# Two-layer encoder with recurrent and state-space mixers, attention, and feed-forward blocks

A Trainium2 kernel in Tile, and a series of changes to it. Each change is traced through the code, then its result is given.

The kernel runs 256 rows of width 2048 through `mixer0`, `ffn(0)`, `mixer1` and `ffn(1)`. Each weight unit is loaded on the sync queue into a `raw` tile, by `stream` after the first four, ScalarE and VectorE split it into `hi` and `lo` tiles, and `mm_chunk` accumulates three matmuls per weight tile and row half into two PSUM tiles of tag `mm`. `pre_norm` transposes and splits the activations into tiles of tag `S`, and `out_norm` normalises the result and adds the residual. Constants sit in the single-buffer pool `cst`, and most small loads go out on the scalar and GpSimd queues. The scheduler derives all data waits and slot waits from the recorded tile accesses, while `issue_after` only adds an order between instructions on one engine.

## The inputs

The reference program's inputs, by name, type and shape:

~~~text
x: float32 [1, 256, 2048]
norm_g: float32 [2, 4, 2048]
w_in_ab: float32 [1, 2048, 6096]
rwkv_mu: float32 [1, 3520]
rwkv_w0: float32 [1, 1024]
rwkv_w2: float32 [1, 96, 1024]
rwkv_a0: float32 [1, 1024]
rwkv_a2: float32 [1, 96, 1024]
rwkv_g2: float32 [1, 256, 1024]
rwkv_k_k: float32 [1, 1024]
rwkv_k_a: float32 [1, 1024]
rwkv_r_k: float32 [1, 16, 64]
rwkv_ln_w: float32 [1, 1024]
rwkv_ln_b: float32 [1, 1024]
ssm_conv_w: float32 [1, 4, 1536]
ssm_conv_b: float32 [1, 1536]
ssm_dt_bias: float32 [1, 16]
ssm_A_log: float32 [1, 16]
ssm_D: float32 [1, 16]
ssm_norm_w: float32 [1, 1024]
w_out_ab: float32 [1, 2048, 2048]
w_qkv: float32 [1, 2048, 6144]
attn_rel_bias: float32 [1, 16, 320]
w_out_c: float32 [1, 2048, 2048]
ffn_w_gate: float32 [2, 2048, 5632]
ffn_w_up: float32 [2, 2048, 5632]
ffn_w_down: float32 [2, 5632, 2048]
~~~

## The kernel

This version passes the check below. Parts that the changes do not touch are left out, as marked.

~~~python
import math
from contextlib import ExitStack
import numpy as np
import concourse.bass as bass
import concourse.tile as tile
from concourse import mybir
from concourse._compat import with_exitstack
F32 = mybir.dt.float32
F32R = mybir.dt.float32r
AF = mybir.ActivationFunctionType
ALU = mybir.AluOpType
AX = mybir.AxisListType
PSUM = bass.MemoryType.PSUM
P = 128
T = 256
D = 2048
KT = D // P
DFF = 5632
NFF = DFF // 512
EPS = 1e-6
PRI_STREAM = 4000
PRI_NORM = 8000
PRI_EVAC = 9000
HEAD, TAIL = 8, 6
PRI_FIRST = 100000
LN_EPS = 64e-5
CW = math.exp(-0.5)
C_ID, C_BLK, C_AA, C_SCAN, C_TRI, C_GT = 0, 128, 256, 384, 640, 768
NCONST = 896
_PF = {}
# ... lines 31 to 37 left out
NPF = _n
N_MU = 28
R_DTB, R_ALOG, R_D, R_G = 0, 16, 32, 48
NROW = 48 + 4 * D
def _consts():
    c = np.zeros((P, NCONST), np.float32)
    i = np.arange(P)
    c[:, C_ID:C_ID + 128] = np.eye(P)
    c[:, C_BLK:C_BLK + 128] = (i[:, None] // 64) == (i[None, :] // 64)
    ii, tt = i[:, None] % 64, i[None, :] % 64
    c[:, C_AA:C_AA + 128] = np.where(i[None, :] < 64, ii < tt, ii <= tt)
    c[:, C_SCAN:C_SCAN + 256] = (np.arange(256) % 64 != 0)[None, :]
    c[:, C_TRI:C_TRI + 128] = i[:, None] <= i[None, :]
    c[:, C_GT:C_GT + 128] = i[:, None] > i[None, :]
    return c
def _units(w):
    k, n = w.shape
    return np.ascontiguousarray(w.reshape(k // 256, 2, P, n // 512, 512).transpose(3, 0, 2, 1, 4))
def _lay_out(x, norm_g, w_in_ab, rwkv_mu, rwkv_w0, rwkv_w2, rwkv_a0, rwkv_a2, rwkv_g2, rwkv_k_k,
# ... lines 57 to 63 left out
    for hf in range(2):
        for base in (1024, 0, 2048):
            pieces.append(w[:, base + 512 * hf:base + 512 * hf + 512])
    pieces += [w[:, 5568:6080], w[:, 4544:5568], w[:, 3520:4544]]
    arr["w_in"] = _units(np.concatenate(pieces, axis=1))
    arr["w_oab"] = _units(w_out_ab[0])
    q, k, v = (w_qkv[0][:, i * D:(i + 1) * D].reshape(D, 4, 512) for i in range(3))
    arr["w_qkv"] = _units(np.stack([q, k, v], axis=2).reshape(D, 3 * D))
    arr["w_oc"] = _units(w_out_c[0])
    for l in range(2):
# ... lines 74 to 76 left out
        arr[f"w_dn{l}"] = _units(ffn_w_down[l])
    pf = np.zeros((P, NPF), np.float32)
    def put(name, vec):
        vec = vec.reshape(-1, P).T
        pf[:, _PF[name]:_PF[name] + vec.shape[1]] = vec
    mu = rwkv_mu[0]
    pf[:96, _PF["mu_wc"]] = mu[3072:3168]
    pf[:96, _PF["mu_ac"]] = mu[3168:3264]
    put("mu_gc", mu[3264:3520])
    put("mu_r", mu[0:1024])
# ... lines 87 to 97 left out
    cw = ssm_conv_w[0][:, order]
    pf[:, _PF["conv_w"]:_PF["conv_w"] + 48] = cw.reshape(4, 12, P).transpose(2, 1, 0).reshape(P, 48)
    put("conv_b", ssm_conv_b[0][order])
    put("g00", norm_g[0, 0])
    put("g02", norm_g[0, 2])
    put("g10", norm_g[1, 0])
    put("g12", norm_g[1, 2])
    arr["pf"] = pf
    arr["rows"] = np.concatenate([ssm_dt_bias[0], ssm_A_log[0], ssm_D[0], norm_g[0, 1], norm_g[0, 3],
                                  norm_g[1, 1], norm_g[1, 3]])[None, :].astype(np.float32)
    arr["w2"] = np.ascontiguousarray(rwkv_w2[0])
    arr["a2"] = np.ascontiguousarray(rwkv_a2[0])
    arr["g2"] = np.ascontiguousarray(rwkv_g2[0].reshape(2, P, 2, 512).transpose(2, 1, 0, 3))
    qp = np.arange(P)[:, None]
# ... lines 112 to 119 left out
    arr["bias"] = np.ascontiguousarray(bias.reshape(4, 4, P, 384).transpose(0, 2, 1, 3))
    arr["cst"] = _consts()
    return arr
@with_exitstack
def encoder_body(ctx: ExitStack, tc: tile.TileContext, A):
    nc = tc.nc
    act, dve, pool, pe = nc.scalar, nc.vector, nc.gpsimd, nc.tensor
    inv = dve
    cst = ctx.enter_context(tc.tile_pool(name="cst", bufs=1))
    wpool = ctx.enter_context(tc.tile_pool(name="wpool", bufs=5))
    ring = [wpool]
    turn = [0]
    S = ctx.enter_context(tc.tile_pool(name="S", bufs=12))
    sm = ctx.enter_context(tc.tile_pool(name="sm", bufs=2))
    pad_sm = sm.tile([P, 16], F32, tag="pad", name="pad_sm", bufs=1)
    pmm = ctx.enter_context(tc.tile_pool(name="pmm", bufs=4, space=PSUM))
    pra = ctx.enter_context(tc.tile_pool(name="pra", bufs=2, space=PSUM))
    psa = ctx.enter_context(tc.tile_pool(name="psa", bufs=2, space=PSUM))
    out_dst = A["out"].rearrange("(t p) (n j) -> p n t j", p=P, j=512)
    x_src = A["x"].rearrange("(t p) (n j) -> p n t j", p=P, j=512)
    def load_x(pool_, tag):
        tiles = []
        for n in range(4):
            t = pool_.tile([P, 2, 512], F32, tag=tag, name=f"x_{tag}_{n}")
            act.dma_start(t, x_src[:, n])
            tiles.append(t)
        return tiles
    warm = S.tile([P, 256], F32, tag="S", name="warm")
    pool.memset(warm, 0.5)
    cc = cst.tile([P, NCONST], F32, name="cc")
    pf = cst.tile([P, NPF], F32, name="pf")
    x_in = [S.tile([P, 2, 512], F32, tag="S", name=f"x_in_{n}") for n in range(4)]
    first = []
    evacs = []
    with tc.high_priority(offset=PRI_FIRST):
        nc.sync.dma_start(cc[:, 0:128], A["cst"][:, 0:128])
        act.dma_start(pf, A["pf"])
        last = None
        for kind, n in (("x", 0), ("w", 0), ("w", 1), ("x", 1), ("w", 2), ("w", 3), ("x", 2), ("x", 3)):
            with tc.issue_after(last.ins) if last is not None else ExitStack():
                if kind == "x":
                    last = nc.sync.dma_start(x_in[n], x_src[:, n])
                else:
                    raw = wpool.tile([P, 2, 512], F32, tag="raw", name=f"raw_first_{n}", bufs=4)
                    last = nc.sync.dma_start(raw, A["w_in"][0, n])
                    first.append(raw)
        tick = cst.tile([P, 1], F32, name="tick")
        gate = pool.tensor_copy(tick, x_in[2][:, 1, 511:512])
        ps = psa.tile([P, 512], F32, tag="sa", name="warm_ps")
        for i in range(6):
            pe.matmul(ps[:, 0:256], lhsT=warm[:, 0:128], rhs=warm, start=True, stop=True)
    ident = cc[:, C_ID:C_ID + 128]
    blk = cc[:, C_BLK:C_BLK + 128]
    mask_aa = cc[:, C_AA:C_AA + 128]
    scan_m = cc[:, C_SCAN:C_SCAN + 256]
    tri = cc[:, C_TRI:C_TRI + 128]
    gt = cc[:, C_GT:C_GT + 128]
    def col(name, i=0, rows=P):
        return pf[:rows, _PF[name] + i:_PF[name] + i + 1]
    rows = cst.tile([P, 48], F32, name="rows")
    act.dma_start(rows, A["rows"][0:1, 0:48].partition_broadcast(P))
    om = cst.tile([P, N_MU], F32, name="om")
    dve.tensor_scalar(om, pf[:, 0:N_MU], -1.0, 1.0, op0=ALU.mult, op1=ALU.add)
    hw0 = cst.tile([P, 16], F32, name="hw0")
    dve.tensor_scalar(hw0, pf[:, _PF["w0"]:_PF["w0"] + 16], 0.5, None, op0=ALU.mult)
    hka = cst.tile([P, 8], F32, name="hka")
    dve.tensor_scalar(hka, pf[:, _PF["k_a"]:_PF["k_a"] + 8], 0.5, None, op0=ALU.mult)
    oka = cst.tile([P, 8], F32, name="oka")
    dve.tensor_scalar(oka, hka, -1.0, 1.0, op0=ALU.mult, op1=ALU.add)
    ncw = cst.tile([P, 1], F32, name="ncw")
    pool.memset(ncw, -0.5 * CW)
    hcv = cst.tile([P, 60], F32, name="hcv")
    dve.tensor_scalar(hcv, pf[:, _PF["conv_w"]:_PF["conv_w"] + 60], 0.5, None, op0=ALU.mult)
    def stream(wname, n, nk):
        src = A[wname]
        for u in range(nk // 2):
            with tc.high_priority(offset=PRI_STREAM):
                if first:
                    raw = first.pop(0)
                else:
                    raw = wpool.tile([P, 2, 512], F32, tag="raw", name=f"raw_{wname}_{n}_{u}", bufs=4)
                    nc.sync.dma_start(raw, src[n, u])
                pair = []
                for h in range(2):
                    wp = ring[turn[0] % len(ring)]
                    turn[0] += 1
                    hi = wp.tile([P, 512], F32R, tag="hi", name=f"hi_{wname}_{n}_{u}_{h}")
                    lo = wp.tile([P, 512], F32R, tag="lo", name=f"lo_{wname}_{n}_{u}_{h}")
                    with tc.issue_after(evacs[u].ins) if wname == "w_in" and n == 0 else ExitStack():
                        act.copy(hi, raw[:, h, :])
                    dve.tensor_tensor(lo, raw[:, h, :], hi.bitcast(F32), op=ALU.subtract)
                    pair.append((hi, lo))
            yield from pair
    def mm_chunk(wname, n, st, width=512, head=0, tail=0):
        nk = 4 * len(st)
        ps = [pmm.tile([P, 512], F32, tag="mm", name=f"mm_{wname}_{n}_{t}") for t in range(2)]
        held = []
        for kt, (hi, lo) in enumerate(stream(wname, n, nk)):
            held.append((kt, hi, lo))
            if head - 1 <= kt < nk - tail or kt == nk - 1:
                for t in range(2):
                    for k_, h_, l_ in held:
                        sh, sl = st[k_ // 4]
                        xh = sh[:, k_ % 4, t * P:(t + 1) * P]
                        xl = sl[:, k_ % 4, t * P:(t + 1) * P]
                        o = ps[t][:, :width]
                        pe.matmul(o, lhsT=xh, rhs=h_[:, :width], start=k_ == 0, stop=False)
                        pe.matmul(o, lhsT=xh, rhs=l_[:, :width], start=False, stop=False)
                        pe.matmul(o, lhsT=xl, rhs=h_[:, :width], start=False, stop=k_ == nk - 1)
                held = []
        return ps
    def rsqrt_mean(ssum, n, eps, tag, shape):
        v = sm.tile(shape, F32, tag="rs_" + tag, name="rs_" + tag)
        dve.tensor_scalar(v, ssum, 1.0 / n, eps, op0=ALU.mult, op1=ALU.add)
        act.activation(v, v, AF.Sqrt)
        dve.reciprocal(v, v)
        return v
    def split_evac(ps, sh, sl, kts, g):
        for i, kt in enumerate(kts):
            gc = g(kt)
            last = act.activation(sh[:, kt % 4, :], ps[:, i, :], AF.Copy, scale=gc)
            dve.scalar_tensor_tensor(sl[:, kt % 4, :], ps[:, i, :], gc, sh[:, kt % 4, :].bitcast(F32),
                                     op0=ALU.mult, op1=ALU.subtract)
        return last
    def pre_norm(xt, gname, tag):
        st = [(S.tile([P, 4, T], F32R, tag="S", name=f"sh_{tag}_{n}"),
               S.tile([P, 4, T], F32R, tag="S", name=f"sl_{tag}_{n}")) for n in range(4)]
        evacs.clear()
        split = 0 if tag == "in" else 2
        for t in range(2):
            for n in range(split):
                sh, sl = st[n]
                with tc.high_priority(offset=PRI_EVAC):
                    ps = psa.tile([P, 4, P], F32, tag="sa", name=f"ph_{tag}_{n}_{t}")
                    for i in range(4):
                        pe.transpose(ps[:, i, :], xt[n][:, t, i * P:(i + 1) * P], ident)
                    for i in range(4):
                        gc = col(gname, 4 * n + i)
                        xh = sh[:, i, t * P:(t + 1) * P]
                        last = act.activation(xh, ps[:, i, :], AF.Copy, scale=gc)
                        dve.scalar_tensor_tensor(sl[:, i, t * P:(t + 1) * P], ps[:, i, :], gc, xh.bitcast(F32),
                                                 op0=ALU.mult, op1=ALU.subtract)
        for n in range(split, 4):
            sh, sl = st[n]
            with tc.high_priority(offset=PRI_NORM):
                for hh in range(2):
                    ps = psa.tile([P, 2, T], F32, tag="sa", name=f"pn_{tag}_{n}_{hh}")
                    for t in range(2):
                        for i in range(2):
                            c0 = (2 * hh + i) * P
                            pe.transpose(ps[:, i, t * P:(t + 1) * P], xt[n][:, t, c0:c0 + P], ident)
                    last = split_evac(ps, sh, sl, [4 * n + 2 * hh, 4 * n + 2 * hh + 1], lambda kt: col(gname, kt))
                    evacs.append(last)
        ssq = sm.tile([P, 2, 4], F32, tag="ssq", name=f"ssq_{tag}")
        for n in range(4):
            for t in range(2):
                junk = sm.tile([P, 512], mybir.dt.bfloat16, tag="junk", name=f"junk_{tag}_{n}_{t}", bufs=1)
                with tc.issue_after(last.ins):
                    act.activation(junk, xt[n][:, t, :], AF.Square, accum_out=ssq[:, t, n:n + 1])
        ssum = sm.tile([P, 2], F32, tag="ssum", name=f"ssum_{tag}")
        dve.tensor_reduce(ssum, ssq, axis=AX.X, op=ALU.add)
        return st, rsqrt_mean(ssum, D, EPS, "pre", [P, 2])
    def out_norm(wname, st, grow, xres, tag, last=False):
        ssq = sm.tile([P, 2, 4], F32, tag="ssq", name=f"ssq_{tag}")
        part = sm.tile([P, 2], F32, tag="part", name=f"part_{tag}")
        rs = sm.tile([P, 2], F32, tag="rs_post", name=f"rs_{tag}")
        mg = []
        for n in range(4):
            gb = sm.tile([P, 512], F32, tag="gb", name=f"gb_{tag}_{n}", bufs=1)
            r0 = R_G + grow * D + n * 512
            with tc.issue_after(gate.ins):
                pool.dma_start(gb, A["rows"][0:1, r0:r0 + 512].partition_broadcast(P))
            ps = mm_chunk(wname, n, st, tail=TAIL if n == 3 else 0)
            m = S.tile([P, 2, 512], F32, tag="S", name=f"m_{tag}_{n}")
            mg.append(m)
            with tc.high_priority(offset=PRI_NORM):
                for t in range(2):
                    junk = sm.tile([P, 512], mybir.dt.bfloat16, tag="junk", name=f"junk_{tag}_{n}_{t}", bufs=1)
                    act.activation(junk, ps[t], AF.Square, accum_out=ssq[:, t, n:n + 1])
                    if n == 3:
                        act.activation(rs[:, t:t + 1], ssq[:, t, 3:4], AF.Sqrt, scale=1.0 / D, bias=part[:, t:t + 1])
                        dve.tensor_tensor(m[:, t, :], ps[t], gb, op=ALU.mult)
                        dve.reciprocal(rs[:, t:t + 1], rs[:, t:t + 1])
                        for j in range(4):
                            dve.scalar_tensor_tensor(mg[j][:, t, :], mg[j][:, t, :], rs[:, t:t + 1], xres[j][:, t, :],
                                                     op0=ALU.mult, op1=ALU.add)
                            if last:
                                nc.sync.dma_start(out_dst[:, j, t], mg[j][:, t, :])
                    else:
                        dve.tensor_tensor(m[:, t, :], ps[t], gb, op=ALU.mult)
                if n == 0:
                    d = sm.tile([P, 1], F32, tag="pre", name=f"pre_{tag}")
                    act.activation(d, ssq[:, 0, 0:1], AF.Sqrt)
                if n == 2:
                    dve.tensor_reduce(part, ssq[:, :, 0:3], axis=AX.X, op=ALU.add)
                    dve.tensor_scalar(part, part, 1.0 / D, EPS, op0=ALU.mult, op1=ALU.add)
        return mg
    def ffn(l, xt):
        st, rs = pre_norm(xt, f"g{l}2", f"f{l}")
        with ExitStack() as mx:
            hp = mx.enter_context(tc.tile_pool(name=f"ff{l}", bufs=2 * NFF, reuse_waits="tile"))
            hid = []
            for j in range(NFF):
                pg = mm_chunk(f"w_gu{l}", 2 * j, st, head=HEAD if j == 0 else 0)
                sg = hp.tile([P, 2, 512], F32, tag="sg", name=f"sg_{l}_{j}", bufs=2)
                for t in range(2):
# ... lines 326 to 330 left out
                sh = hp.tile([P, 4, T], F32R, tag="hid", name=f"hh_{l}_{j}")
                sl = hp.tile([P, 4, T], F32R, tag="hid", name=f"hl_{l}_{j}")
                for hh in range(2):
                    ps = psa.tile([P, 2, T], F32, tag="sa", name=f"ht_{l}_{j}_{hh}")
                    for i in range(2):
                        for t in range(2):
                            c0 = (2 * hh + i) * P
                            pe.transpose(ps[:, i, t * P:(t + 1) * P], sg[:, t, c0:c0 + P], ident)
                    act.copy(sh[:, 2 * hh:2 * hh + 2, :], ps)
                    dve.tensor_tensor(sl[:, 2 * hh:2 * hh + 2, :], ps, sh[:, 2 * hh:2 * hh + 2, :].bitcast(F32),
                                      op=ALU.subtract)
                hid.append((sh, sl))
            return out_norm(f"w_dn{l}", hid, 2 * l + 1, xt, f"fo{l}", last=l == 1)
    def mixer0(xt):
        st, rs = pre_norm(xt, "g00", "in")
        with tc.issue_after(evacs[5].ins):
            act.dma_start(cc[:, 128:NCONST], A["cst"][:, 128:NCONST])
        hrs = sm.tile([P, 2], F32, tag="hrs", name="hrs")
        dve.tensor_scalar(hrs, rs, 0.5, None, op0=ALU.mult)
        with ExitStack() as mx:
            R = mx.enter_context(tc.tile_pool(name="R", bufs=9, reuse_waits="tile"))
            R1 = mx.enter_context(tc.tile_pool(name="R1", bufs=1, reuse_waits="tile"))
            R2 = mx.enter_context(tc.tile_pool(name="R2", bufs=2, reuse_waits="tile"))
            M = mx.enter_context(tc.tile_pool(name="M", bufs=4, reuse_waits="tile"))
            def r4(name, dt=F32, shape=(P, 4, T)):
                return R.tile(list(shape), dt, tag="r4", name=name)
            def m4(name, shape):
                return M.tile(list(shape), F32, tag="m4", name=name)
            def proj(n, width=512):
                ps = mm_chunk("w_in", n, st, width)
                tm = R2.tile([P, 2, 512], F32, tag="tm", name=f"tm_{n}")
                for t in range(2):
                    act.activation(tm[:, t, :width], ps[t][:, :width], AF.Copy, scale=rs[:, t:t + 1])
                return tm
            def tr2(tm, c0s, width=P, name=""):
                ps = psa.tile([P, 2, T], F32, tag="sa", name=f"tr_{name}")
                for i, c0 in enumerate(c0s):
                    for t in range(2):
                        pe.transpose(ps[:width, i, t * P:(t + 1) * P], tm[:, t, c0:c0 + width], ident)
                return ps
            def shift_mix(ps, out, mi, n=P):
                act.activation(out, ps, AF.Copy, scale=om[:n, mi:mi + 1])
                dve.scalar_tensor_tensor(out[:, 1:T], ps[:, 0:T - 1], pf[:n, mi:mi + 1], out[:, 1:T],
                                         op0=ALU.mult, op1=ALU.add)
            tm0 = proj(0, 464)
            wa = R1.tile([96, 2, T], F32, tag="wa", name="wa")
# ... lines 377 to 380 left out
            sg = R1.tile([P, 2, T], F32, tag="sgc", name="sgc")
# ... lines 382 to 386 left out
            dt = R1.tile([P, 2, 16], F32, tag="dt", name="dt")
            adt = R1.tile([P, 2, 16], F32, tag="adt", name="adt")
            e1 = sm.tile([P, 2, 16], F32, tag="e1", name="e1")
            e2 = sm.tile([P, 2, 16], F32, tag="e2", name="e2")
            e3 = sm.tile([P, 2, 16], F32, tag="e3", name="e3")
            nA = sm.tile([P, 16], F32, tag="nA", name="nA")
            def rowbc(r0):
                return rows[:, None, r0:r0 + 16].broadcast_to([P, 2, 16])
            dve.tensor_tensor(dt, tm0[:, :, 448:464], rowbc(R_DTB), op=ALU.add)
            dve.tensor_scalar(e1, dt, -1.0, None, op0=ALU.mult)
# ... lines 397 to 406 left out
            dve.scalar_tensor_tensor(dt, dt, 0.0, e3, op0=ALU.max, op1=ALU.add)
            act.activation(nA, rows[:, R_ALOG:R_ALOG + 16], AF.Exp)
            dve.tensor_scalar(nA, nA, -1.0, None, op0=ALU.mult)
            dve.tensor_tensor(adt, dt, nA[:, None, :].broadcast_to([P, 2, 16]), op=ALU.mult)
            def c64(ap):
                return ap.rearrange("p q (c t) -> p (q c) t", t=64)
            yst = []
            def rwkv_half(hf):
                f0 = 4 * hf
                w2 = R1.tile([96, 2, 512], F32, tag="wg", name=f"w2_{hf}")
                with tc.issue_after(gate.ins):
                    pool.dma_start(w2[:, 0, :], A["w2"][:, hf * 512:(hf + 1) * 512])
                    pool.dma_start(w2[:, 1, :], A["a2"][:, hf * 512:(hf + 1) * 512])
                k = r4(f"k{hf}")
                r = r4(f"r{hf}")
                bkv = R1.tile([P, 16, 192], F32, tag="bkv", name=f"bkv{hf}")
                for which in range(3):
                    tm = proj(1 + 3 * hf + which)
                    for q2 in range(2):
                        ps = tr2(tm, [256 * q2, 256 * q2 + 128], P, f"{which}{hf}{q2}")
                        for i in range(2):
# ... lines 428 to 430 left out
                            elif which == 1:
                                shift_mix(ps[:, i, :], r[:, q, :], _PF["mu_r"] + f0 + q)
                            else:
                                mi = _PF["mu_v"] + f0 + q
                                mu = pf[:, mi:mi + 1]
                                vo = bkv[:, 4 * q:4 * q + 4, 128:192]
                                act.activation(vo, ps[:, i, :].rearrange("p (c t) -> p c t", t=64), AF.Copy,
# ... lines 438 to 443 left out
                    if which == 0:
                        lw = r4(f"lw{hf}")
                        a = r4(f"a{hf}")
                        for wi, dst in ((0, lw), (1, a)):
                            for q2 in range(2):
                                ps = pra.tile([P, 2, T], F32, tag="ra", name=f"lo{hf}{wi}{q2}")
                                for i in range(2):
                                    q = 2 * q2 + i
                                    pe.matmul(ps[:, i, :], lhsT=w2[:, wi, q * P:(q + 1) * P], rhs=wa[:, wi, :],
                                              start=True, stop=True)
                                for i in range(2):
# ... lines 455 to 460 left out
                        for q in range(4):
                            dve.tensor_tensor_scan(c[:, q, :], scan_m, lw[:, q, :], 0.0, op0=ALU.mult, op1=ALU.add)
                        dve.tensor_tensor(lw, c, lw, op=ALU.subtract)
                        kk = r4(f"kk{hf}")
                        for q in range(4):
                            act.activation(kk[:, q, :], k[:, q, :], AF.Square, scale=col("k_k", f0 + q))
                        for q2 in range(2):
                            ps = pra.tile([P, 2, T], F32, tag="ra", name=f"ss{hf}{q2}")
# ... lines 469 to 476 left out
                        wt = R2.tile([P, 16], F32, tag="wt", name=f"wt{hf}")
# ... lines 478 to 492 left out
                    elif which == 1:
# ... lines 494 to 499 left out
                        AA = R1.tile([P, 32, 128], F32, tag="AA", name=f"AA{hf}")
                        for ch in range(4):
                            pss = [pra.tile([P, 4, 128], F32, tag="ra", name=f"aa{hf}{ch}{hp}") for hp in range(2)]
# ... lines 503 to 511 left out
                        NBS = r4(f"NB{hf}", shape=(P, 32, 32))
                        NB = NBS[0:64]
                        TG = r4(f"TG{hf}", shape=(64, 32, 32))
                        tmp = R1.tile([64, 256], F32, tag="itmp", name=f"itmp{hf}")
# ... lines 516 to 518 left out
                        for i in range(1, 31):
# ... lines 520 to 523 left out
                            inv.tensor_tensor(NB[:, i + 1:32, 0:i], NB[:, i + 1:32, 0:i], tv, op=ALU.add)
                        pool.memset(NB.rearrange("p t i -> p (t i)")[:, 0:1024:33], 1.0)
                g2 = R1.tile([P, 2, 512], F32, tag="wg", name=f"g2_{hf}")
                pool.dma_start(g2, A["g2"][hf])
                bv = r4(f"bv{hf}")
                for q2 in range(2):
                    ps = pra.tile([P, 2, T], F32, tag="ra", name=f"bo{hf}{q2}")
# ... lines 531 to 535 left out
                for ch in range(4):
                    ps = pra.tile([P, 4, 128], F32, tag="ra", name=f"bt{hf}{ch}")
                    for q in range(4):
                        pe.transpose(ps[:, q, :], bkv[:, 4 * q + ch, 0:128], ident)
                    act.copy(bkt[ch // 2][:, ch % 2], ps)
                    ps = pra.tile([P, 512], F32, tag="ra", name=f"vt{hf}{ch}")
                    for q in range(4):
# ... lines 543 to 545 left out
                Sf = R1.tile([64, 32, 64], F32, tag="bkv", name=f"Sf{hf}")
# ... lines 547 to 551 left out
                for b2 in range(2):
                    ps = pra.tile([P, 16, 32], F32, tag="ra", name=f"ga{hf}{b2}")
# ... lines 554 to 558 left out
                for b2 in range(2):
                    ps = pra.tile([P, 16, 32], F32, tag="ra", name=f"gb{hf}{b2}")
# ... lines 561 to 568 left out
                H = None
                Hs2 = []
                for ch in range(4):
                    UV = uv[ch // 2][:, ch % 2, :]
                    Hs2.append(H)
                    ps = pra.tile([P, 4, 64], F32, tag="ra", name=f"cx{hf}{ch}")
# ... lines 575 to 586 left out
                    X = R2.tile([P, 4, 64], F32, tag="X", name=f"X{hf}{ch}", bufs=1)
                    act.copy(X, ps)
                    ps = pra.tile([P, 4, 64], F32, tag="ra", name=f"cu{hf}{ch}")
                    for q in range(4):
                        for hp in range(2):
                            s = slice(64 * hp, 64 * hp + 64)
                            S_ = S1[:, ch, q, :] if hp else Sf[:, 8 * ch + q, :]
# ... lines 594 to 597 left out
                    if ch < 3:
                        ps = pra.tile([P, 4, 64], F32, tag="ra", name=f"ch{hf}{ch}")
# ... lines 600 to 605 left out
                        Hn = R2.tile([P, 4, 128], F32, tag="H", name=f"H{hf}{ch}")
# ... lines 607 to 609 left out
                        if H is not None:
                            src = R2.tile([P, 4, 64], F32, tag="Ht", name=f"Ht{hf}{ch}", bufs=1)
# ... lines 612 to 618 left out
                    if ch % 2:
                        ps = pra.tile([P, 512], F32, tag="ra", name=f"cy{hf}{ch}")
# ... lines 621 to 636 left out
                    if ch < 3:
                        H = Hn
                yv = y.rearrange("p t (h v) -> p (t h) v", v=64)
                mean = sm.tile([P, 16], F32, tag="mean", name=f"mean{hf}")
# ... lines 641 to 645 left out
                var = sm.tile([P, 16], F32, tag="var", name=f"var{hf}")
# ... lines 647 to 650 left out
                sh = S.tile([P, 4, T], F32R, tag="S", name=f"yah{hf}")
                sl = S.tile([P, 4, T], F32R, tag="S", name=f"yal{hf}")
                for q2 in range(2):
                    ps = pra.tile([P, 2, T], F32, tag="ra", name=f"yt{hf}{q2}")
# ... lines 655 to 664 left out
                    ps = pra.tile([P, 2, T], F32, tag="ra", name=f"g{hf}{q2}")
# ... lines 666 to 670 left out
                    dve.tensor_tensor(y2, ps, y2, op=ALU.mult)
                    act.copy(sh[:, 2 * q2:2 * q2 + 2, :], y2)
                    dve.tensor_tensor(sl[:, 2 * q2:2 * q2 + 2, :], y2, sh[:, 2 * q2:2 * q2 + 2, :].bitcast(F32),
                                      op=ALU.subtract)
                yst.append((sh, sl))
            for hf in range(2):
                rwkv_half(hf)
            def conv_silu(ps, i, ft, out):
                w = 4 * ft
                act.activation(out, ps[:, i, :], AF.Identity, scale=hcv[:, w + 3:w + 4], bias=hcv[:, 48 + ft:49 + ft])
                for j in range(1, 4):
                    dve.scalar_tensor_tensor(out[:, j:T], ps[:, i, 0:T - j], hcv[:, w + 3 - j:w + 4 - j], out[:, j:T],
                                             op0=ALU.mult, op1=ALU.add)
            def conv_chunk(n, ft0, dst):
                tm = proj(n)
                for q2 in range(2):
                    ps = tr2(tm, [256 * q2, 256 * q2 + 128], P, f"cv{n}{q2}")
                    for i in range(2):
                        conv_silu(ps, i, ft0 + 2 * q2 + i, dst[:, 2 * q2 + i, :])
                th = tm.rearrange("p t j -> p (t j)").rearrange("p (f t) -> p f t", t=T)
                act.activation(th, dst, AF.Tanh)
                dve.scalar_tensor_tensor(dst, th, 1.0, dst, op0=ALU.add, op1=ALU.mult)
            bc = M.tile([P, 4, T], F32, tag="bc", name="bc", bufs=1)
            conv_chunk(7, 0, bc)
            btm = M.tile([P, 2, 128], F32, tag="btm", name="btm", bufs=1)
            ps = psa.tile([P, 2, T], F32, tag="sa", name="btp")
# ... lines 697 to 699 left out
            dec = M.tile([P, 2, 16], F32, tag="dec", name="dec", bufs=1)
            ps = psa.tile([P, 2, 16], F32, tag="sa", name="decp")
# ... lines 702 to 704 left out
            SM = M.tile([P, 2, 2, 128], F32, tag="SM", name="SM", bufs=1)
            ps = psa.tile([P, 2, 2, 128], F32, tag="sa", name="scp")
# ... lines 707 to 712 left out
            def hb(ap):
                return ap.rearrange("p (h v) -> p h v", v=64)
            def hbc(ap):
                return ap[:, :, None].broadcast_to([P, 8, 64])
            ygs = []
            for g in range(2):
# ... lines 719 to 721 left out
                for t in range(2):
                    ps = psa.tile([P, 512], F32, tag="sa", name=f"xt{g}{t}")
                    for q in range(4):
                        pe.transpose(ps[:, q * P:(q + 1) * P], xf[:, q, t * P:(t + 1) * P], ident)
                    act.copy(xs[:, t, :], ps)
                xc = m4(f"xc{g}", (P, 2, 512))
                yg = xs
                h8 = slice(8 * g, 8 * g + 8)
                Hs = None
                for t in range(2):
                    dve.tensor_tensor(hb(xc[:, t, :]), hb(xs[:, t, :]), hbc(dt[:, t, h8]), op=ALU.mult)
                    L = m4(f"L{g}{t}", (P, 8, 128))
                    pool.tensor_tensor(L, gt[:, None, :].broadcast_to([P, 8, 128]),
                                       adt[:, t, h8, None].broadcast_to([P, 8, 128]), op=ALU.mult)
                    for h4 in range(2):
                        ps = psa.tile([P, 4, 128], F32, tag="sa", name=f"sg{g}{t}{h4}")
# ... lines 738 to 740 left out
                    dve.tensor_tensor(L, L, SM[:, g, t, None, :].broadcast_to([P, 8, 128]), op=ALU.mult)
                    dve.tensor_tensor(hb(yg[:, t, :]), hb(xs[:, t, :]), hbc(rows[:, R_D + 8 * g:R_D + 8 * g + 8]),
                                      op=ALU.mult)
                    ps = psa.tile([P, 512], F32, tag="sa", name=f"yd{g}{t}")
# ... lines 745 to 748 left out
                    if t == 0:
                        xd = M.tile([P, 512], F32, tag="xd", name=f"xd{g}", bufs=1)
                        dve.tensor_tensor(hb(xd), hb(xc[:, 0, :]), hbc(dec[:, 0, h8]), op=ALU.mult)
                        ps = psa.tile([P, 512], F32, tag="sa", name=f"hs{g}")
                        pe.matmul(ps, lhsT=btm[:, g, :], rhs=xd, start=True, stop=True)
                        Hs = R2.tile([P, 512], F32, tag="H", name=f"Hs{g}")
                        act.copy(Hs, ps)
                    else:
                        ps = psa.tile([P, 512], F32, tag="sa", name=f"yo{g}")
                        pe.matmul(ps, lhsT=bc[:, 2 + g, P:T], rhs=Hs, start=True, stop=True)
                        yo = M.tile([P, 512], F32, tag="xd", name=f"yo{g}", bufs=1)
                        dve.tensor_tensor(hb(yo), hb(ps), hbc(dec[:, 1, h8]), op=ALU.mult)
                        dve.tensor_tensor(yg[:, t, :], yg[:, t, :], yo, op=ALU.add)
                ygs.append(yg)
            for g in range(2):
                yg = ygs[g]
                ps2 = mm_chunk("w_in", 10 + g, st)
                z = m4(f"z{g}", (P, 2, 512))
                zt = R2.tile([P, 2, 512], F32, tag="tm", name=f"zt{g}")
                sq = sm.tile([P, 2], F32, tag="gsq", name=f"gsq{g}")
# ... lines 769 to 777 left out
                sh = S.tile([P, 4, T], F32R, tag="S", name=f"ybh{g}")
                sl = S.tile([P, 4, T], F32R, tag="S", name=f"ybl{g}")
                for q2 in range(2):
                    ps = psa.tile([P, 2, T], F32, tag="sa", name=f"yb{g}{q2}")
# ... lines 782 to 785 left out
                    split_evac(ps, sh, sl, [2 * q2, 2 * q2 + 1], lambda kt: col("norm_w", 4 * g + kt))
                yst.append((sh, sl))
        wx = ctx.enter_context(tc.tile_pool(name="wx", bufs=4, reuse_waits="tile"))
        ring[:] = [wpool, wx, wpool, wx, wpool, wx, wpool, wx, wpool]
        with ExitStack() as mx:
            xres = load_x(mx.enter_context(tc.tile_pool(name="X0", bufs=4, reuse_waits="tile")), "x0")
            return out_norm("w_oab", yst, 0, xres, "o0")
    def mixer1(xt):
        st, rs = pre_norm(xt, "g10", "qkv")
        rq = sm.tile([P, 2], F32, tag="rq", name="rq")
        dve.tensor_scalar(rq, rs, P ** -0.5, None, op0=ALU.mult)
        with ExitStack() as mx:
            B = mx.enter_context(tc.tile_pool(name="B", bufs=2, reuse_waits="tile"))
            O = mx.enter_context(tc.tile_pool(name="O", bufs=8, reuse_waits="tile"))
            ost = []
            for g in range(4):
                bias = B.tile([P, 4, 384], F32, tag="bias", name=f"bias{g}")
                pool.dma_start(bias, A["bias"][g])
                fm = []
                for which in range(2):
                    ps2 = mm_chunk("w_qkv", 3 * g + which, st, head=HEAD if g + which == 0 else 0)
                    tm = B.tile([P, 2, 512], F32, tag="tm", name=f"qk{g}{which}")
                    sc = rq if which == 0 else rs
                    for t in range(2):
                        act.activation(tm[:, t, :], ps2[t], AF.Copy, scale=sc[:, t:t + 1])
                    f = B.tile([P, 4, T], F32, tag=f"fm{which}", name=f"fm{g}{which}")
                    for q2 in range(2):
                        ps = psa.tile([P, 2, T], F32, tag="sa", name=f"qt{g}{which}{q2}")
# ... lines 814 to 817 left out
                        if q2 == 0:
                            act.copy(f[:, 0:2, :], ps)
                        else:
                            dve.tensor_copy(f[:, 2:4, :], ps)
                    fm.append(f)
                qf, kf = fm
                pts = []
                for h in range(4):
                    ps = pra.tile([P, 384], F32, tag="ra", name=f"sc{g}{h}")
                    pe.matmul(ps[:, 0:128], lhsT=qf[:, h, 0:P], rhs=kf[:, h, 0:P], start=True, stop=True)
                    pe.matmul(ps[:, 128:384], lhsT=qf[:, h, P:T], rhs=kf[:, h, :], start=True, stop=True)
                    s = B.tile([P, 384], F32, tag="s", name=f"s{g}{h}")
                    dve.tensor_tensor(s, ps, bias[:, h, :], op=ALU.add)
                    mxv = sm.tile([P, 4], F32, tag="mx", name=f"mx{g}{h}")
# ... lines 832 to 840 left out
                    ps = pra.tile([P, 384], F32, tag="ra", name=f"pt{g}{h}")
                    for i in range(3):
                        pe.transpose(ps[:, i * P:(i + 1) * P], s[:, i * P:(i + 1) * P], ident)
                    pt = B.tile([P, 384], F32, tag="pt", name=f"ptr{g}{h}", bufs=6)
                    act.copy(pt, ps)
                    pts.append(pt)
                ps2 = mm_chunk("w_qkv", 3 * g + 2, st)
                v = B.tile([P, 2, 512], F32, tag="v", name=f"v{g}")
                for t in range(2):
                    act.activation(v[:, t, :], ps2[t], AF.Copy, scale=rs[:, t:t + 1])
                sh = O.tile([P, 4, T], F32R, tag="o", name=f"oh{g}")
                sl = O.tile([P, 4, T], F32R, tag="o", name=f"ol{g}")
                for h in range(4):
                    ps = pra.tile([P, T], F32, tag="ra", name=f"ov{g}{h}")
# ... lines 855 to 857 left out
                    pe.matmul(ps[:, P:T], lhsT=v[:, 1, h * P:(h + 1) * P], rhs=pts[h][:, T:384], start=False, stop=True)
                    act.copy(sh[:, h, :], ps)
                    dve.tensor_tensor(sl[:, h, :], ps, sh[:, h, :].bitcast(F32), op=ALU.subtract)
                ost.append((sh, sl))
            return out_norm("w_oc", ost, 2, xt, "o1")
    x1 = mixer0(x_in)
    x2 = ffn(0, x1)
    x3 = mixer1(x2)
    ffn(1, x3)
def kernel(**inputs):
    import concourse.bacc as _bacc
    from concourse.bass_utils import run_bass_kernel_spmd as _run
    arrays = _lay_out(**{k: np.asarray(v) for k, v in inputs.items()})
    nc = _bacc.Bacc("TRN2", target_bir_lowering=False, num_devices=1)
    aps = {k: nc.dram_tensor("in_" + k, a.shape, mybir.dt.from_np(a.dtype), kind="ExternalInput").ap()
           for k, a in arrays.items()}
    aps["out"] = nc.dram_tensor("out_0", (T, D), F32, kind="ExternalOutput").ap()
    with tile.TileContext(nc) as tc:
        encoder_body(tc, aps)
    r = _run(nc, [{"in_" + k: a for k, a in arrays.items()}], core_ids=[0])
    return r.results[0]["out_0"].reshape(1, T, D)
~~~

## The check

Each version is built for the chip and then run in the instruction-level simulator with its race detector on. The run must end, and the outputs must be finite and agree with the reference within bounds. A version can fail by a data race (a PSUM bank conflict among them), a semaphore race, a deadlock, NaN or inf, wrong values, a read of memory that it has not written, or a refusal by the build. The simulator fills memory that was never written with NaN and refuses most reads of bytes that still belong to an earlier tile. Tile gives a tile its slot at its first write; tiles of one tag take their slots in the order in which the code first writes them, while other ready work may be reordered; a deadlock over slots is found when the kernel is built.

## Change 1, to the kernel above

~~~diff
--- before.py
+++ after.py
@@ -153,7 +153,7 @@
     evacs = []
     with tc.high_priority(offset=PRI_FIRST):
         nc.sync.dma_start(cc[:, 0:128], A["cst"][:, 0:128])
-        act.dma_start(pf, A["pf"])
+        nc.sync.dma_start(pf, A["pf"])
         last = None
         for kind, n in (("x", 0), ("w", 0), ("w", 1), ("x", 1), ("w", 2), ("w", 3), ("x", 2), ("x", 3)):
             with tc.issue_after(last.ins) if last is not None else ExitStack():
@@ -287,8 +287,7 @@
         for n in range(4):
             gb = sm.tile([P, 512], F32, tag="gb", name=f"gb_{tag}_{n}", bufs=1)
             r0 = R_G + grow * D + n * 512
-            with tc.issue_after(gate.ins):
-                pool.dma_start(gb, A["rows"][0:1, r0:r0 + 512].partition_broadcast(P))
+            pool.dma_start(gb, A["rows"][0:1, r0:r0 + 512].partition_broadcast(P))
             ps = mm_chunk(wname, n, st, tail=TAIL if n == 3 else 0)
             m = S.tile([P, 2, 512], F32, tag="S", name=f"m_{tag}_{n}")
             mg.append(m)
~~~

The load of `pf` moves from the scalar queue to the sync queue, ahead of the `x_in` and `raw_first` loads, and the `gb` loads in `out_norm` lose their `issue_after(gate.ins)` edge. Two things are to be checked: whether every reader of `pf` still waits for its load to land, and whether each `gb` load waits for the last reader of the single `gb` slot without that edge.

`pf` is an untagged tile of `cst`, written once, now by `nc.sync.dma_start(pf, A["pf"])`. Its readers include VectorE operations (`om`, `hw0`, `hka`, `hcv`) and operations that take a scale through `col`, such as the `act.activation` in `split_evac`. All are traced after the load, so each carries a read-after-write dependency on it. The Trainium skill, "DMA: Bandwidth & Descriptors", states that completion is not FIFO per issuing engine and that only the full semaphore count shows the data has landed. The readers wait on that completion, so the choice of queue does not matter to them.

Tag `gb` has one slot, and four `out_norm` calls send 16 tiles through it. Each tile has one load and two readers, `dve.tensor_tensor(m[:, t, :], ps[t], gb, op=ALU.mult)` for `t` 0 and 1. The next load is a first write, so it gets the slot only after both. Besides their own `gb`, those readers need only their own chunk's `ps` and `m`, never a later `gb`. The edge to `gate`, a single early copy, protected none of this, and `A["rows"]` is a kernel input.

Verdict: it passes the check.

Result: the version passed the check.

## Change 2, to the kernel above

~~~diff
--- before.py
+++ after.py
@@ -414,9 +414,8 @@
             def rwkv_half(hf):
                 f0 = 4 * hf
                 w2 = R1.tile([96, 2, 512], F32, tag="wg", name=f"w2_{hf}")
-                with tc.issue_after(gate.ins):
-                    pool.dma_start(w2[:, 0, :], A["w2"][:, hf * 512:(hf + 1) * 512])
-                    pool.dma_start(w2[:, 1, :], A["a2"][:, hf * 512:(hf + 1) * 512])
+                pool.dma_start(w2[:, 0, :], A["w2"][:, hf * 512:(hf + 1) * 512])
+                pool.dma_start(w2[:, 1, :], A["a2"][:, hf * 512:(hf + 1) * 512])
                 k = r4(f"k{hf}")
                 r = r4(f"r{hf}")
                 bkv = R1.tile([P, 16, 192], F32, tag="bkv", name=f"bkv{hf}")
~~~

The two loads that fill `w2` in `rwkv_half` are no longer queued behind `gate` on the GpSimd queue. Two things are to be checked: whether each fill of the one-slot tag `wg` waits for all readers of the tile that held it before, and whether the matmuls reading `w2` wait for both halves, `w2[:, 0, :]` and `w2[:, 1, :]`, to land.

Tag `wg` of `R1` has one slot, and the code writes its tiles in the order `w2` and `g2` for `hf` 0, then `w2` and `g2` for `hf` 1. A tile gives up the slot only when all its recorded accessors are done. For `w2` the accessors are two loads and eight matmuls, over two values each of `wi`, `q2` and `i`. The `g2` load is the next first write and takes the slot after them. The first `w2` finds the slot empty, and `gate`, one copy out of `x_in[2]`, never touched this tag. It only set a place on the GpSimd queue.

The first load writes `w2[:, 0, :]` and the second writes `w2[:, 1, :]`, both from kernel inputs. A matmul reads `w2[:, wi, q * P:(q + 1) * P]`, so `wi` 0 depends on the first load and `wi` 1 on the second. Both loads are traced ahead of the matmuls, and each matmul waits for the completion of the load it depends on. The removed edge carried no data into either half.

Verdict: it passes the check.

Result: the version passed the check.

## Change 3, on top of change 2

~~~diff
--- before.py
+++ after.py
@@ -153,7 +153,7 @@
     evacs = []
     with tc.high_priority(offset=PRI_FIRST):
         nc.sync.dma_start(cc[:, 0:128], A["cst"][:, 0:128])
-        act.dma_start(pf, A["pf"])
+        nc.sync.dma_start(pf, A["pf"])
         last = None
         for kind, n in (("x", 0), ("w", 0), ("w", 1), ("x", 1), ("w", 2), ("w", 3), ("x", 2), ("x", 3)):
             with tc.issue_after(last.ins) if last is not None else ExitStack():
@@ -287,8 +287,7 @@
         for n in range(4):
             gb = sm.tile([P, 512], F32, tag="gb", name=f"gb_{tag}_{n}", bufs=1)
             r0 = R_G + grow * D + n * 512
-            with tc.issue_after(gate.ins):
-                pool.dma_start(gb, A["rows"][0:1, r0:r0 + 512].partition_broadcast(P))
+            pool.dma_start(gb, A["rows"][0:1, r0:r0 + 512].partition_broadcast(P))
             ps = mm_chunk(wname, n, st, tail=TAIL if n == 3 else 0)
             m = S.tile([P, 2, 512], F32, tag="S", name=f"m_{tag}_{n}")
             mg.append(m)
@@ -343,8 +342,6 @@
             return out_norm(f"w_dn{l}", hid, 2 * l + 1, xt, f"fo{l}", last=l == 1)
     def mixer0(xt):
         st, rs = pre_norm(xt, "g00", "in")
-        with tc.issue_after(evacs[5].ins):
-            act.dma_start(cc[:, 128:NCONST], A["cst"][:, 128:NCONST])
         hrs = sm.tile([P, 2], F32, tag="hrs", name="hrs")
         dve.tensor_scalar(hrs, rs, 0.5, None, op0=ALU.mult)
         with ExitStack() as mx:
~~~

The `pf` load moves to the sync queue, the `gb` loads lose their edge to `gate`, and the load of `cc[:, 128:NCONST]` in `mixer0` is removed. Two things are to be checked: whether each `gb` load waits for the readers of the tile before it in its slot, and whether every column read through `blk`, `mask_aa`, `scan_m`, `tri` and `gt` is written before its first read.

Tag `gb` has one slot. Each tile is loaded once and read by two `dve.tensor_tensor(m[:, t, :], ps[t], gb, op=ALU.mult)` operations. The next load is a first write and gets the slot only when both are done. This place holds without the edge, and the readers of `pf` follow its load through their dependency on either queue.

`cc` has `NCONST` = 896 columns. The load that remains is `nc.sync.dma_start(cc[:, 0:128], A["cst"][:, 0:128])`, which fills the 128 columns of `ident`. The removed line filled the other 768. `scan_m` is columns 384 to 639 and is read by `dve.tensor_tensor_scan(c[:, q, :], scan_m, lw[:, q, :], 0.0, op0=ALU.mult, op1=ALU.add)`. `gt` is columns 768 to 895 and is read by `pool.tensor_tensor(L, gt[:, None, :]...`. With no writer of those columns there is no dependency to wait on, so these operations read bytes of `cc` that were never filled. On a chip the scan would multiply by whatever those SBUF bytes held, so the harm is real there too.

Verdict: it reads memory that it has not written, or goes out of bounds.

Result: the version read memory that it had not written, or went out of bounds.

~~~text
RuntimeError: Attempt to read data for sbuf tensor cc_79 (id: 7) accessed memory that's uninitialized
~~~

## Change 4, on top of change 2

~~~diff
--- before.py
+++ after.py
@@ -153,7 +153,7 @@
     evacs = []
     with tc.high_priority(offset=PRI_FIRST):
         nc.sync.dma_start(cc[:, 0:128], A["cst"][:, 0:128])
-        act.dma_start(pf, A["pf"])
+        nc.sync.dma_start(pf, A["pf"])
         last = None
         for kind, n in (("x", 0), ("w", 0), ("w", 1), ("x", 1), ("w", 2), ("w", 3), ("x", 2), ("x", 3)):
             with tc.issue_after(last.ins) if last is not None else ExitStack():
@@ -163,10 +163,9 @@
                     raw = wpool.tile([P, 2, 512], F32, tag="raw", name=f"raw_first_{n}", bufs=4)
                     last = nc.sync.dma_start(raw, A["w_in"][0, n])
                     first.append(raw)
-        tick = cst.tile([P, 1], F32, name="tick")
-        gate = pool.tensor_copy(tick, x_in[2][:, 1, 511:512])
+        act.dma_start(cc[:, 128:NCONST], A["cst"][:, 128:NCONST])
         ps = psa.tile([P, 512], F32, tag="sa", name="warm_ps")
-        for i in range(6):
+        for i in range(4):
             pe.matmul(ps[:, 0:256], lhsT=warm[:, 0:128], rhs=warm, start=True, stop=True)
     ident = cc[:, C_ID:C_ID + 128]
     blk = cc[:, C_BLK:C_BLK + 128]
@@ -287,8 +286,7 @@
         for n in range(4):
             gb = sm.tile([P, 512], F32, tag="gb", name=f"gb_{tag}_{n}", bufs=1)
             r0 = R_G + grow * D + n * 512
-            with tc.issue_after(gate.ins):
-                pool.dma_start(gb, A["rows"][0:1, r0:r0 + 512].partition_broadcast(P))
+            pool.dma_start(gb, A["rows"][0:1, r0:r0 + 512].partition_broadcast(P))
             ps = mm_chunk(wname, n, st, tail=TAIL if n == 3 else 0)
             m = S.tile([P, 2, 512], F32, tag="S", name=f"m_{tag}_{n}")
             mg.append(m)
@@ -343,8 +341,6 @@
             return out_norm(f"w_dn{l}", hid, 2 * l + 1, xt, f"fo{l}", last=l == 1)
     def mixer0(xt):
         st, rs = pre_norm(xt, "g00", "in")
-        with tc.issue_after(evacs[5].ins):
-            act.dma_start(cc[:, 128:NCONST], A["cst"][:, 128:NCONST])
         hrs = sm.tile([P, 2], F32, tag="hrs", name="hrs")
         dve.tensor_scalar(hrs, rs, 0.5, None, op0=ALU.mult)
         with ExitStack() as mx:
~~~

The `pf` load moves to the sync queue, the `cc[:, 128:NCONST]` load moves into the opening block, `tick`, `gate` and the `gb` edge go, and four warm-up matmuls replace six. Two things are to be checked: whether readers of `blk`, `mask_aa`, `scan_m`, `tri` and `gt` wait for the moved load, and whether no remaining code needs `gate` for a name or an order.

Two loads write `cc`: the sync load fills columns 0 to 127, and the moved `act.dma_start(cc[:, 128:NCONST], A["cst"][:, 128:NCONST])` fills 128 to 895. `blk`, `mask_aa`, `scan_m`, `tri` and `gt` start at 128, 256, 384, 640 and 768, and `gt` ends at 895, so the second load covers all five. It is traced in the opening block, ahead of the scan over `scan_m` and the `gt` multiply, and each such reader waits for its completion. `pre_norm` takes only `ident` from `cc`.

`gate` served `issue_after(gate.ins)` around the `w2` loads, absent from the version it starts from, and around the `gb` loads, which lose it here. `tick` had no reader. The single `gb` slot still orders each load behind the two multiplies of the tile before. `evacs` remains, with 8 entries for the `evacs[u]` of `u` 0 to 7. The four warm-up matmuls write a `ps` that nothing reads; when they end, `warm` frees the `S` slot that the thirteenth tile of the tag, the last of the eight split tiles, needs.

Verdict: it passes the check.

Result: the version passed the check.

## Change 5, on top of change 4

~~~diff
--- before.py
+++ after.py
@@ -126,7 +126,7 @@
     act, dve, pool, pe = nc.scalar, nc.vector, nc.gpsimd, nc.tensor
     inv = dve
     cst = ctx.enter_context(tc.tile_pool(name="cst", bufs=1))
-    wpool = ctx.enter_context(tc.tile_pool(name="wpool", bufs=5))
+    wpool = ctx.enter_context(tc.tile_pool(name="wpool", bufs=3))
     ring = [wpool]
     turn = [0]
     S = ctx.enter_context(tc.tile_pool(name="S", bufs=12))
@@ -160,7 +160,7 @@
                 if kind == "x":
                     last = nc.sync.dma_start(x_in[n], x_src[:, n])
                 else:
-                    raw = wpool.tile([P, 2, 512], F32, tag="raw", name=f"raw_first_{n}", bufs=4)
+                    raw = wpool.tile([P, 2, 512], F32, tag="raw", name=f"raw_first_{n}")
                     last = nc.sync.dma_start(raw, A["w_in"][0, n])
                     first.append(raw)
         act.dma_start(cc[:, 128:NCONST], A["cst"][:, 128:NCONST])
@@ -196,19 +196,17 @@
                 if first:
                     raw = first.pop(0)
                 else:
-                    raw = wpool.tile([P, 2, 512], F32, tag="raw", name=f"raw_{wname}_{n}_{u}", bufs=4)
+                    raw = wpool.tile([P, 2, 512], F32, tag="raw", name=f"raw_{wname}_{n}_{u}")
                     nc.sync.dma_start(raw, src[n, u])
-                pair = []
-                for h in range(2):
-                    wp = ring[turn[0] % len(ring)]
-                    turn[0] += 1
-                    hi = wp.tile([P, 512], F32R, tag="hi", name=f"hi_{wname}_{n}_{u}_{h}")
-                    lo = wp.tile([P, 512], F32R, tag="lo", name=f"lo_{wname}_{n}_{u}_{h}")
-                    with tc.issue_after(evacs[u].ins) if wname == "w_in" and n == 0 else ExitStack():
-                        act.copy(hi, raw[:, h, :])
-                    dve.tensor_tensor(lo, raw[:, h, :], hi.bitcast(F32), op=ALU.subtract)
-                    pair.append((hi, lo))
-            yield from pair
+                wp = ring[turn[0] % len(ring)]
+                turn[0] += 1
+                hi = wp.tile([P, 2, 512], F32R, tag="hi", name=f"hi_{wname}_{n}_{u}")
+                lo = wp.tile([P, 2, 512], F32R, tag="lo", name=f"lo_{wname}_{n}_{u}")
+                with tc.issue_after(evacs[u].ins) if wname == "w_in" and n == 0 else ExitStack():
+                    act.copy(hi, raw)
+                dve.tensor_tensor(lo, raw, hi.bitcast(F32), op=ALU.subtract)
+            for h in range(2):
+                yield hi[:, h, :], lo[:, h, :]
     def mm_chunk(wname, n, st, width=512, head=0, tail=0):
         nk = 4 * len(st)
         ps = [pmm.tile([P, 512], F32, tag="mm", name=f"mm_{wname}_{n}_{t}") for t in range(2)]
@@ -780,8 +778,8 @@
                             pe.transpose(ps[:, i, t * P:(t + 1) * P], yg[:, t, c0:c0 + P], ident)
                     split_evac(ps, sh, sl, [2 * q2, 2 * q2 + 1], lambda kt: col("norm_w", 4 * g + kt))
                 yst.append((sh, sl))
-        wx = ctx.enter_context(tc.tile_pool(name="wx", bufs=4, reuse_waits="tile"))
-        ring[:] = [wpool, wx, wpool, wx, wpool, wx, wpool, wx, wpool]
+        wx = ctx.enter_context(tc.tile_pool(name="wx", bufs=2, reuse_waits="tile"))
+        ring[:] = [wpool, wx, wpool, wx, wpool]
         with ExitStack() as mx:
             xres = load_x(mx.enter_context(tc.tile_pool(name="X0", bufs=4, reuse_waits="tile")), "x0")
             return out_norm("w_oab", yst, 0, xres, "o0")
~~~

Each `hi` and `lo` tile now covers a whole unit of two weight tiles, `wpool` has three buffers for every tag including `raw`, and `wx` and `ring` shrink to match. Two things are to be checked: whether the fourth `raw_first` load can get a slot without waiting on work queued behind it, and whether the `wpool` and `wx` slots cover the units `mm_chunk` holds under `HEAD` and `TAIL`.

`raw` now takes the pool's 3 slots. The chain issues loads in the order x0, w0, w1, x1, w2, w3, x2, x3, each after the one before. Three `raw_first` tiles fill the slots, and the fourth needs the first released.

The first is read by `act.copy(hi, raw)`, which `issue_after(evacs[u].ins)` places behind `evacs[0]`. That is the last `act.activation` of `split_evac` for `n` 0, `hh` 0, and it writes the first `sh` tile, of tag `S`. Tiles of `S` are first written in code order: `warm`, the four `x_in`, then `sh`. So `sh` waits for the loads of `x_in[2]` and `x_in[3]`, although `S` has 12 slots, and both loads are chained after the fourth `raw_first` load. The circle is closed. The two `sa` slots stay full of transposes awaiting evacuation into that `sh`.

`HEAD` holds 4 units, at most 3 in `wpool` and 2 in `wx`; `TAIL` holds 3 units, at most 2 in each. Those fit the 3 and 2 slots, but the opening loads never get past the fourth `raw_first`.

Verdict: it deadlocks.

Result: the version deadlocked.

~~~text
DeadlockException: Deadlock detected!
Tile g2_0_1123 (needed by I-1124, InstDMACopy from kernel.py::520) is waiting for a slot of tag 'wg' of pool 'R1' (bufs=1); all of that tag's slots are held by w2_0_427.
Tile H02_1411 (needed by I-1412, InstMemset from kernel.py::601) is waiting for a slot of tag 'H' of pool 'R2' (bufs=2); all of that tag's slots are held by H00_1298, H01_1342.
Tile gb_o0_1_3874 (needed by I-3875, InstDMACopy from kernel.py::287) is waiting for a slot of tag 'gb' of pool 'sm' (bufs=1); all of that tag's slots are held by gb_o0_0_3717.
Tile raw_first_3_95 (needed by I-96, InstDMACopy from kernel.py::164) is waiting for a slot of tag 'raw' of pool 'wpool' (bufs=3); all of that tag's slots are held by raw_first_0_88, raw_first_1_90, raw_first_2_93.
[cut]
~~~
